# A change to a kernel

A Trainium2 kernel in raw Bass. Each change is traced through the code before it is run; then its result is given, and at the end why.

## The inputs

From the reference program:

~~~python
D_MODEL = 1024
BATCH = 1
SEQ = 512
DEPTH = 2
DEC_BATCH = 1
DEC_SEQ = 32
PAST_LEN = 128
CHUNK = 64
N_MIXERS = 2
N_POOL_LAYERS = (DEPTH + 1) // 2
N_ATTN_LAYERS = DEPTH // 2
POOL_WINDOWS = (2, 4, 8, 16)
N_POOL_GROUPS = 4
POOL_GROUP = D_MODEL // N_POOL_GROUPS
POOL_HIST = max(POOL_WINDOWS) - 1
N_HEADS = 16
HEAD_DIM = D_MODEL // N_HEADS
LEFT_CHUNKS = 8
BAND_CHUNKS = LEFT_CHUNKS + 1
REL_MAX = 256
N_REL = CHUNK + REL_MAX
N_GROUPS = 4
EXPERTS_PER_GROUP = 8
N_EXPERTS = N_GROUPS * EXPERTS_PER_GROUP
TOP_K = 2
D_EXPERT = D_MODEL // 2
MOE_BLOCK = 128
EPS = 1e-6
kernel_name = "streaming_pool_bandattn_hmoe"
f32 = jnp.float32
_drawn_inputs = setup_inputs
def setup_inputs(seed: int = 0) -> dict:
    key = jax.random.key(seed)
    ks = jax.random.split(key, 24)
    def nrm(k, shape, scale):
        return scale * jax.random.normal(k, shape, f32)
    kv_keep = min(LEFT_CHUNKS * CHUNK, PAST_LEN)
    return {
        "x_prompt": nrm(ks[0], (BATCH, SEQ, D_MODEL), 1.0),
        "x_sample": nrm(ks[1], (DEC_BATCH, DEC_SEQ, D_MODEL), 1.0),
        "cache_pool": nrm(ks[2], (N_POOL_LAYERS, DEC_BATCH, POOL_HIST, D_MODEL), 1.0),
        "cache_k": nrm(ks[3], (N_ATTN_LAYERS, DEC_BATCH, kv_keep, N_HEADS, HEAD_DIM), 1.0),
        "cache_v": nrm(ks[4], (N_ATTN_LAYERS, DEC_BATCH, kv_keep, N_HEADS, HEAD_DIM), 1.0),
        "norm_mix": 1.0 + nrm(ks[5], (DEPTH, D_MODEL), 0.02),
        "norm_ffn": 1.0 + nrm(ks[6], (DEPTH, D_MODEL), 0.02),
        "pool_w": nrm(ks[7], (N_POOL_LAYERS, N_POOL_GROUPS, POOL_GROUP, POOL_GROUP), POOL_GROUP ** -0.5),
        "pool_scale": 0.3 + nrm(ks[8], (N_POOL_LAYERS, D_MODEL), 0.05),
        "attn_w_qkv": nrm(ks[9], (N_ATTN_LAYERS, D_MODEL, 3 * D_MODEL), D_MODEL ** -0.5),
        "attn_w_o": nrm(ks[10], (N_ATTN_LAYERS, D_MODEL, D_MODEL), D_MODEL ** -0.5),
        "attn_q_gain": 1.0 + nrm(ks[11], (N_ATTN_LAYERS, HEAD_DIM), 0.02),
        "attn_k_gain": 1.0 + nrm(ks[12], (N_ATTN_LAYERS, HEAD_DIM), 0.02),
        "attn_rel_bias": nrm(ks[13], (N_ATTN_LAYERS, N_HEADS, N_REL), 0.1),
        "moe_w_r1": nrm(ks[14], (DEPTH, D_MODEL, N_GROUPS), D_MODEL ** -0.5),
        "moe_b_r1": nrm(ks[15], (DEPTH, N_GROUPS), 0.01),
        "moe_w_r2": nrm(ks[16], (DEPTH, N_GROUPS, D_MODEL, EXPERTS_PER_GROUP), D_MODEL ** -0.5),
        "moe_b_r2": nrm(ks[17], (DEPTH, N_GROUPS, EXPERTS_PER_GROUP), 0.01),
        "moe_w_gate": nrm(ks[18], (DEPTH, N_EXPERTS, D_MODEL, D_EXPERT), D_MODEL ** -0.5),
        "moe_w_up": nrm(ks[19], (DEPTH, N_EXPERTS, D_MODEL, D_EXPERT), D_MODEL ** -0.5),
        "moe_w_down": nrm(ks[20], (DEPTH, N_EXPERTS, D_EXPERT, D_MODEL), D_EXPERT ** -0.5),
    }
def setup_inputs(seed=0):
    import zlib
    import numpy as np
    out = dict(_drawn_inputs(seed))
    spreads = {}
    factors = {'attn_q_gain': 6.623, 'attn_k_gain': 3.13, 'moe_b_r1': 3.589, 'attn_rel_bias': 2.718}
    for name, (base, spread) in spreads.items():
        noise = np.random.default_rng([zlib.crc32(name.encode()), seed]).standard_normal(out[name].shape)
        drawn = base * np.exp(spread * noise) if base else spread * noise
        out[name] = __import__('jax').numpy.asarray(drawn.astype(out[name].dtype))
    for name, factor in factors.items():
        out[name] = (out[name] * factor).astype(out[name].dtype)
    return out
~~~

## The kernel

This version passes the check below. Parts that the changes do not touch are left out, as marked.

~~~python
from contextlib import ExitStack
import numpy as np
import concourse.bass as bass
from concourse import mybir
P = 128
F32 = mybir.dt.float32
F32R = mybir.dt.float32r
I32 = mybir.dt.int32
ALU = mybir.AluOpType
ACT = mybir.ActivationFunctionType
AX = mybir.AxisListType
EPS = 1e-6
# ... lines 13 to 15 left out
BLK = 64
NEG = -1e30
PAD = 4096.0
# ... lines 19 to 27 left out
        at = sum(x.shape[1] for x in parts)
# ... lines 29 to 42 left out
    tok = np.arange(NT)[None, :] * P + p[:, None]
# ... lines 44 to 58 left out
def encoder(nc, A, O, cols):
    S, D = A["x_prompt"].shape[1:]
    SS = A["x_sample"].shape[1]
    T = S + SS
    NT = -(-T // P)
    ROWS = [P] * (NT - 1) + [SS]
    assert S == (NT - 1) * P and SS == 32 and T == S + SS
    KT = D // P
    NH, HD = A["cache_k"].shape[3:]
    PAIRS = NH // 2
    KEEP = A["cache_k"].shape[2]
    L, NEXP, _, FE = A["moe_w_gate"].shape
    FT = FE // P
    NG = A["moe_w_r1"].shape[2]
    EPG = A["moe_w_r2"].shape[3]
    NR = NG + NEXP
    OVF = (2 * T - 1) // BLK
    NB = NEXP + OVF
    STEPS = -(-T // BLK)
    PW = D // len(POOL_WINDOWS)
    XROWS, YROWS = T, 2 * T
# ... lines 80 to 85 left out
    QKV_PIECES = 3 * D // 512
    xn_dram = [nc.dram_tensor(f"xn{l}", (XROWS, D), F32, kind="Internal").ap() for l in range(L)]
    yb_dram = [nc.dram_tensor(f"yb{l}", (YROWS, D), F32, kind="Internal").ap() for l in range(L)]
    ctx = ExitStack()
    with ctx:
        def sb(name, shape, dt=F32):
            return ctx.enter_context(nc.sbuf_tensor(name, shape, dt))
        def sem(name):
            return ctx.enter_context(nc.semaphore(name))
# ... lines 95 to 102 left out
        nat = sb("nat", [P, NT * D])
        third_at = -(-nc.sbuf_base // 32) * 32
        third_pair = sb("third_pair", [P, 2, KT * T])
        hT_hi = nc.alloc_sbuf_tensor_at("hT_hi", [P, KT, T], F32R, offset=third_at)
        hT_lo = nc.alloc_sbuf_tensor_at("hT_lo", [P, KT, T], F32R, offset=third_at + 4 * KT * T)
        xT = sb("xT", [P, 2, KT * BLK])
        hidT = sb("hidT", [P, FT * BLK])
        qk = sb("qk", [P, 2, KT * T])
        gain = sb("gain", [P, D])
# ... lines 112 to 116 left out
        idx_gather = sb("idx_gather", [BLK, NB], I32)
        idx_scatter = sb("idx_scatter", [BLK, NB], I32)
        slot_gate = sb("slot_gate", [BLK, NB])
        ovf_expert = sb("ovf_expert", [1, OVF], I32)
        ovf_count = sb("ovf_count", [1, 1], I32)
        gcol = [sb(f"gcol{u}", [BLK, 1], I32) for u in range(2)]
        scol = [sb(f"scol{u}", [BLK, 1], I32) for u in range(2)]
        ps = ctx.enter_context(nc.psum_tensor("ps", [P, 8, 512], F32))
        def const(name, rows=P):
            at, n = cols[name]
            return cst[0:rows, at:at + n]
        ident = const("ident")
# ... lines 129 to 136 left out
        rows_h = qk_flat[:, 0:NT * D].rearrange("p (i d) -> p i d", i=NT)
        at = NT * D
# ... lines 139 to 159 left out
        def scratch(where, *shape):
            n = int(np.prod(shape))
            flat = nat[:, :] if where == "nat" else qk_flat
            a = flat[:, taken[where]:taken[where] + n]
            taken[where] += n
            assert taken[where] <= (NT * D if where == "nat" else 2 * KT * T), where
            names = "abcd"[:len(shape)]
            if len(shape) > 1:
                a = a.rearrange(f"p ({' '.join(names)}) -> p {' '.join(names)}", **dict(zip(names, shape)))
            return a
        PT = 2 * NT
        r = {}
        for name in ("m1", "s1", "pg", "kk", "ma", "mb", "dg", "eg", "den", "rden"):
            r[name] = scratch("nat", NT)
        for name in ("gate", "exp", "step", "slot", "blk", "away"):
# ... lines 175 to 181 stand in the diff
        for name in ("l2", "l2b", "eq2", "a0", "a1"):
            r[name] = scratch("nat", NT, EPG)
        r["M"] = scratch("nat", NT, NEXP)
# ... lines 185 to 197 stand in the diff
        kcT = a4[:, 0:PAIRS * KEEP].rearrange("p (c t) -> p c t", c=PAIRS)
        v_cache = a4[:, D:2 * D]
# ... lines 200 to 218 left out
        gain_in = sem("gain_in")
        router_in = per_layer("router_in")
# ... lines 221 to 230 left out
        h_ready = sem("h_ready")
        delta_ps = sem("delta_ps")
        delta_sb = sem("delta_sb")
        pool_y = sem("pool_y")
        x_mixed = per_layer("x_mixed")
        rows_out = sem("rows_out")
        hT_ps = sem("hT_ps")
# ... lines 238 to 253 stand in the diff
        scol_set = per_layer("scol_set")
        gathered = [[sem(f"gathered{l}_{u}") for u in range(2)] for l in range(L)]
# ... lines 256 to 325 left out
        def tok(i):
            return slice(i * P, i * P + ROWS[i])
        def landed(l, s, turn):
            return turn * 16 + 16 * (l * len(range(s, NEXP, BUFFERS)) + 1)
        def f32(a):
            return a.bitcast(F32)
# ... lines 332 to 338 left out
            body(NEXP - 1, 1, NEXP // 2 - 1, NEXP - 1)
        XT_BANK, GU_BANK, HT_BANK, Y_BANK = 0, 1, 2, 3
# ... lines 341 to 348 stand in the diff
        OT_ALL = PAIRS + 1
        def heads_through(t):
# ... lines 351 to 355 left out
        def stat(t, k, n=1):
            at = 8 * (t % 4) + k
            return small[:, at:at + n]
        def transposed_bank(ph, i):
            return QKT_BANK if ph == 2 else 2 * (i % 2)
        block = ctx.enter_context(nc.Block())
        @block.sync
        def _(sp):
            sp.dma_start(cst[:, :], A["consts"]).then_inc(consts_in, 16)
# ... lines 365 to 390 left out
            for l in range(L):
# ... lines 392 to 402 left out
                load_gate(l, 1, 1)
                load_up(l, 1, 1)
# ... lines 405 to 414 stand in the diff
                load_up(l, 3, 0)
                def body(b, turn, s):
# ... lines 417 to 437 left out
                if l == 0:
                    for j in range(ATT_PIECES):
# ... lines 440 to 450 left out
                        src = (wqkv[:, :, j * 512:(j + 1) * 512] if j < QKV_PIECES
                               else wo[:, :, (j - QKV_PIECES) * 512:(j - QKV_PIECES + 1) * 512])
                        sp.dma_start(to, src).then_inc(piece_in[j % SLOTS], 16)
# ... lines 454 to 456 left out
        def _(pool):
# ... lines 458 to 460 left out
            def load_router(l):
                pool.dma_start(rw[:, :, 0:NG], rw1(l)).then_inc(router_in[l], 16)
                for g in range(NG):
                    pool.dma_start(rw[:, :, NG + g * EPG:NG + (g + 1) * EPG], rw2(l, g)).then_inc(router_in[l], 16)
                pool.dma_start(r["bias"][:, 0:NG], A["moe_b_r1"][l:l + 1, :].broadcast_to((P, NG))).then_inc(router_in[l], 16)
                pool.dma_start(r["bias"][:, NG:NR], A["moe_b_r2"][l:l + 1].rearrange("o g e -> o (g e)").broadcast_to((P, NEXP))).then_inc(router_in[l], 16)
# ... lines 467 to 474 stand in the diff
                pool.indirect_dma_start(
                    out=xg[v], out_offset=None, in_=xn_dram[l],
                    in_offset=bass.IndirectOffsetOnAxis(ap=gcol[v][:, :], axis=0),
                    bounds_check=XROWS - 1, oob_is_err=False).then_inc(gathered[l][v], 16)
            def scatter(l, j, v, half, stage):
                if stage >= 2:
                    pool.wait_ge(scattered[l][v], half * 16)
                pool.tensor_copy(scol[v][:, :], idx_scatter[:, bass.ds(j, 1)]).then_inc(scol_set[l], 1)
# ... lines 483 to 490 left out
            def experts(l):
                pool.wait_ge(x_mixed[l], NT)
                if l == 1:
                    pool.wait_ge(v_out, 16 * 2 * NT)
                for u in range(2):
# ... lines 496 to 502 stand in the diff
                    if stage < NEXP - 1:
                        gather(l, b + 1, 1 - par, half + par, stage + 1)
                    if stage >= 2:
                        scatter(l, b - 2, par, half - 1, stage - 2)
# ... lines 507 to 510 left out
                with pool.If(n_ovf > 0):
                    for u in range(2):
                        pool.wait_ge(gathered[l][u], 16 * (NEXP // 2))
                        pool.wait_ge(scattered[l][u], 16 * (NEXP // 2))
                    pool.wait_ge(xT_ps[l], NEXP)
                    with pool.Fori(0, n_ovf) as j:
                        pool.tensor_copy(gcol[0][:, :], idx_gather[:, bass.ds(j + NEXP, 1)]).then_inc(o_col[l], 1)
# ... lines 518 to 593 left out
        def _(act):
            own = [0]
            def link(ins):
                own[0] += 1
                ins.then_inc(act_own, 1)
                act.wait_ge(act_own, own[0])
            def root_mean_square(ph, i, out):
                n = ROWS[i]
                link(act.activation(out, x[0:n, i, :], ACT.Square, accum_out=ssq[0:n, ph, i:i + 1]))
                act.activation(std[0:n, ph, i:i + 1], ssq[0:n, ph, i:i + 1], ACT.Sqrt,
                               bias=const("eps", n), scale=1.0 / D).then_inc(std_ready, 1)
            def split_att(j, quarters=range(QUARTERS)):
                for q in quarters:
# ... lines 607 to 611 left out
                    act.activation(w_hi[:, q, :], ring[:, j % SLOTS, q * QUART:(q + 1) * QUART],
                                   ACT.Copy).then_inc(split_hi, 1)
            def transpose_out(ph, i):
                n = ROWS[i]
                act.wait_ge(hT_ps, (ph - 1) * NT + i + 1)
                b = transposed_bank(ph, i)
                act.activation(hT_hi[:, 0:KT, i * P:i * P + n],
# ... lines 619 to 631 stand in the diff
                if i >= 2:
                    act.wait_ge(pool_y, i - 1)
# ... lines 634 to 667 stand in the diff
            def hidT_out(l, b):
                act.wait_ge(hidT_ps[l], b + 1)
                act.activation(hidT[:, :], ps[:, HT_BANK, 0:FT * BLK], ACT.Copy).then_inc(hidT_sb[l], 1)
            def y_out(l, j, v, half, stage):
# ... lines 672 to 674 left out
                act.activation(yb[v][:, 512:D], ps[BLK:P, Y_BANK, :], ACT.Copy).then_inc(y_hi[l], 1)
            def experts(l):
# ... lines 677 to 693 left out
                with act.If(n_ovf > 0):
                    with act.Fori(0, n_ovf) as j:
                        act.wait_ge(o_xT_ps[l], j + 1)
                        act.activation(xT[:, 0, :], ps[:, XT_BANK, :], ACT.Copy).then_inc(o_xT_sb[l], 1)
                        act.wait_ge(o_used[l], j * 2 + 1)
                        act.activation(silu, ps[BLK:P, GU_BANK, :], ACT.Silu).then_inc(o_silu[l], 1)
                        act.wait_ge(o_hidT_ps[l], j + 1)
# ... lines 701 to 707 stand in the diff
                src = A["attn_q_gain" if k == 0 else "attn_k_gain"]
                act.dma_start(qk_gain[:, k, :], src[0:1, :].broadcast_to((P, HD))).then_inc(qk_gain_in, 16)
# ... lines 710 to 715 left out
            act.dma_start(k_cache_nat, A["cache_k"][0, 0].rearrange("t h d -> t (h d)")).then_inc(k_cache_in, 16)
# ... lines 717 to 730 left out
            def head_roots(m):
# ... lines 732 to 734 left out
                act.activation(qstat[0:n, c + 8:c + 16], qstat[0:n, c:c + 8], ACT.Sqrt,
                               bias=const("eps", n), scale=1.0 / HD).then_inc(q_std, 1)
# ... lines 737 to 746 left out
            for j in range(QKV_PIECES):
# ... lines 748 to 752 left out
                if j == QKV_PIECES - 1:
                    act.wait_ge(split_lo, QUARTERS * (QKV_PIECES - 1))
                    for c in range(2):
                        act.wait_ge(kcT_ps, c + 1)
                        act.activation(kcT[:, 4 * c:4 * c + 4, :],
                                       ps[:, QKT_BANK + c, :].rearrange("p (c t) -> p c t", c=4),
                                       ACT.Copy).then_inc(kcT_sb, 1)
# ... lines 760 to 764 left out
                        head_roots(j * NT + i)
                else:
# ... lines 767 to 773 stand in the diff
                    act.wait_ge(s_biased, heads_through(t - 1) + hd + 1)
                    p = p_sb[t % 4][hd][:, 0:n]
                    act.activation(p, p, ACT.Exp, scale=-1.0, bias=stat(t, hd),
                                   accum_out=stat(t, 2 + hd)).then_inc(p_ready, 1)
            def pT_out(t):
# ... lines 779 to 782 left out
                if t < PROMPT_UNITS:
                    n = unit_keys(t)
                    act.activation(to[:, 0:n], ps[:, PT_BANK, 0:n], ACT.Copy).then_inc(pT_first, 1)
                else:
                    act.activation(to[:, 0:P], ps[:, PT_BANK, 0:P], ACT.Copy)
                    act.activation(to[0:SS, P:2 * P], ps[0:SS, PT_BANK, P:2 * P], ACT.Copy).then_inc(pT_first, 1)
            def oT_out(pr):
                act.wait_ge(o_ps, TILES * (pr + 1))
                act.activation(hT_hi[:, pr, 0:S].rearrange("p (i t) -> p i t", i=TILES),
                               ps[:, OT_BANK + pr % 2, :].rearrange("p (i t) -> p i t", i=TILES)[:, :, ::-1],
                               ACT.Copy).then_inc(oT_hi_sb, 1)
# ... lines 794 to 800 left out
            act.wait_ge(o_ps, UNITS)
            act.activation(hT_hi[:, :, S:T], ps[:, OT_BANK, 0:PAIRS * SS].rearrange("p (c t) -> p c t", c=PAIRS)[:, :, ::-1],
# ... lines 803 to 808 stand in the diff
                dst = O[0][0, i * P:(i + 1) * P, :] if i < NT - 1 else O[1][0]
                act.dma_start(dst, x[0:ROWS[i], i, :]).then_inc(rows_out, 16)
        @block.vector
        def _(dve):
            own = [0]
            def link(ins):
                own[0] += 1
                ins.then_inc(dve_own, 1)
                dve.wait_ge(dve_own, own[0])
            V = nc.vector
            def normalise(ph, i, out, g):
                n = ROWS[i]
                dve.wait_ge(std_ready, ph * NT + i + 1)
                link(V.reciprocal(rstd[0:n, ph, i:i + 1], std[0:n, ph, i:i + 1]))
                V.scalar_tensor_tensor(out=out, in0=x[0:n, i, :], scalar=rstd[0:n, ph, i:i + 1], in1=g[0:n, :],
                                       op0=ALU.mult, op1=ALU.mult).then_inc(h_ready, 1)
            def split_att(j, quarters=range(QUARTERS)):
                for q in quarters:
                    dve.wait_ge(split_hi, QUARTERS * j + q + 1)
                    V.tensor_tensor(w_lo[:, q, :], ring[:, j % SLOTS, q * QUART:(q + 1) * QUART],
                                    f32(w_hi[:, q, :]), ALU.subtract).then_inc(split_lo, 1)
            def transpose_out(ph, i):
                n = ROWS[i]
                b = transposed_bank(ph, i)
                cols_i = slice(i * P, i * P + n)
                dve.wait_ge(hT_hi_sb, (ph - 1) * NT + i + 1)
                V.tensor_tensor(hT_lo[:, 0:KT, cols_i],
                                ps[:, b:b + 2, :].rearrange("p b (c t) -> p (b c) t", c=4)[:, :, 0:n],
                                f32(hT_hi[:, 0:KT, cols_i]), ALU.subtract).then_inc(hT_sb, 1)
            dve.wait_ge(pool_gain_in, 16)
# ... lines 839 to 844 stand in the diff
                b = 4 + 2 * (i % 2)
                link(V.tensor_tensor(y_tmp[0:n, :], ps[0:n, b:b + 2, :].rearrange("p b c -> p (b c)"),
                                     pool_scale[0:n, :], ALU.mult))
# ... lines 848 to 853 stand in the diff
                ph = 1 + 2 * l
                lg = r["logit"]
                if l == 0:
                    dve.wait_ge(rows_out, 32)
# ... lines 858 to 875 stand in the diff
                sg = (P, NT, NG)
                se = (P, NT, EPG)
                sx = (P, NT, NEXP)
                link(V.reduce_max(r["m1"], l1, AX.X))
                ins = V.tensor_tensor(r["d1"], l1, bc(r["m1"], sg, 2), ALU.subtract)
                ins.then_inc(route_exp_in, 1)
# ... lines 882 to 891 left out
                src = r["l2"]
                for k in range(2):
# ... lines 894 to 899 left out
                    if k == 0:
                        link(V.scalar_tensor_tensor(out=r["l2b"], in0=r["a0"], scalar=NEG, in1=r["l2"],
                                                    op0=ALU.mult, op1=ALU.add))
                        src = r["l2b"]
                V.tensor_tensor(r["dg"], r["mb"], r["ma"], ALU.subtract).then_inc(route_exp_in, 1)
                for k in range(2):
                    a4 = r[f"a{k}"].unsqueeze(2).broadcast_to((P, NT, NG, EPG))
                    ins = V.tensor_tensor(r["A"][:, k, :, :].rearrange("p i (g e) -> p i g e", g=NG), a4, oh4, ALU.mult)
# ... lines 908 to 920 left out
                link(V.tensor_tensor(r["gate"][:, 0:NT], r["pg"], r["rden"], ALU.mult))
                link(V.tensor_tensor(r["gate"][:, NT:PT], r["gate"][:, 0:NT], r["eg"], ALU.mult))
# ... lines 923 to 928 left out
                V.tensor_tensor(tmp[:, 0, :, :].rearrange("p (k i) e -> p k i e", k=2), r["A"],
                                bc(ranks, (P, 2, NT, NEXP), 1), ALU.mult)
# ... lines 931 to 933 left out
                link(V.tensor_tensor(r["offs"], r["incl"], r["extra"], ALU.subtract))
                link(V.tensor_tensor(tmp[:, 1, :, :], chosen_rows, bc(r["offs"], sp, 1), ALU.mult))
# ... lines 936 to 946 left out
                link(V.scalar_tensor_tensor(out=r["away"], in0=r["step"], scalar=0.0, in1=r["away"],
                                            op0=ALU.is_equal, op1=ALU.mult))
                link(V.tensor_tensor(r["blk"], r["blk"], r["away"], ALU.add))
                so, sn, s4 = (P, PT, BLK), (P, PT, NB), (P, 2, NT, NB)
                tb = r["tmp2"][:, 0:PT * NB].rearrange("p (m b) -> p m b", m=PT)
# ... lines 952 to 969 stand in the diff
                link(V.reduce_sum(r["extra"][:, 0:OVF], ta, AX.X))
# ... lines 971 to 979 stand in the diff
                    dve.wait_ge(scattered[l][v], half * 16)
                V.tensor_copy(yb[v][:, 0:512], ps[0:BLK, Y_BANK, :]).then_inc(y_lo[l], 1)
            def gated(j):
                return V.scalar_tensor_tensor(out=hidden, in0=silu, scalar=slot_gate[:, bass.ds(j, 1)],
# ... lines 984 to 1002 left out
            def combine(l, i):
                n = ROWS[i]
                rows = yc[i % len(yc)]
                dve.wait_ge(yc_in[i], 16 * (l + 1))
                link(V.tensor_tensor(rows[0:n, 0:D], rows[0:n, 0:D], rows[0:n, D:2 * D], ALU.add))
                V.tensor_tensor(x[0:n, i, :], x[0:n, i, :], rows[0:n, 0:D], ALU.add).then_inc(x_done[l], 1)
                dve.wait_ge(x_done[l], i + 1)
# ... lines 1010 to 1016 stand in the diff
                if 1 <= t <= NT:
                    normalise(2, t - 1, rows_h[0:ROWS[t - 1], t - 1, :], gain)
# ... lines 1019 to 1049 left out
            def biased(t):
# ... lines 1051 to 1061 left out
                for hd in range(unit_heads(t)):
                    bias = (bias_pair[t // TILES % 2][:, hd, 512 - n:512] if t < PROMPT_UNITS
# ... lines 1064 to 1100 left out
            for hf in range(2):
                if hf == 1:
                    split_att(QKV_PIECES + 1, [QUARTERS - 1])
                for i in range(NT):
# ... lines 1105 to 1107 left out
                    ins = V.tensor_tensor(x[0:n, i, hf * 512:(hf + 1) * 512], x[0:n, i, hf * 512:(hf + 1) * 512],
                                          ps[0:n, m % RAW_BANKS, :], ALU.add)
                    ins.then_inc(x_mixed[1] if hf == 1 else x_half, 1)
# ... lines 1111 to 1115 left out
        def _(pe):
            mm = nc.tensor.matmul
            def split_product(out, x_hi, x_lo, w_h, w_l, start, stop):
                mm(out, x_hi, w_h, start=start, stop=False)
                mm(out, x_lo, w_h, start=False, stop=False)
                return mm(out, x_hi, w_l, start=False, stop=stop)
            def transposes(ph, i):
                n = ROWS[i]
# ... lines 1124 to 1132 stand in the diff
                last.then_inc(hT_ps, 1)
            pe.wait_ge(consts_in, 16)
            pe.wait_ge(bands_in, 16)
            def deltas(i):
                n = ROWS[i]
                pe.wait_ge(h_ready, i + 1)
                if i >= 2:
# ... lines 1140 to 1145 stand in the diff
                    band = gain[:, (2 * g + (i == 0)) * P:(2 * g + (i == 0) + 1) * P]
                    last = mm(out, pool_h[0:n, i, c * P:(c + 1) * P], band[0:n, 0:n], start=True, stop=True,
# ... lines 1148 to 1152 left out
                last.then_inc(delta_ps, 1)
            deltas(0)
            pe.wait_ge(pool_maps_in, 32)
            for i in range(NT):
                if i + 1 < NT:
                    deltas(i + 1)
# ... lines 1159 to 1164 stand in the diff
                    for k in range(2):
                        last = mm(out, dT[i % 2][:, 2 * g + k, 0:n], band_w[:, 2 * g + k, :], start=(k == 0), stop=(k == 1))
# ... lines 1167 to 1190 stand in the diff
                   skip_group_check=True)
                for i in range(NT):
                    behind = ps[:, 0, (i + 1) * NEXP:(NT + 1) * NEXP].rearrange("p (k e) -> p k e", e=NEXP)
# ... lines 1194 to 1205 stand in the diff
                    last = nc.tensor.transpose(ps[:, XT_BANK, k * BLK:(k + 1) * BLK], src[:, k, :], ident[0:BLK, 0:BLK])
                return last
            def gate_up(buf, gate, up):
                for k in range(KT):
                    at = slice(k * 512, (k + 1) * 512)
                    rows = xT[:, buf, k * BLK:(k + 1) * BLK]
# ... lines 1212 to 1214 left out
            def down(slot):
                for k in range(FT):
                    rows = hidT[:, k * BLK:(k + 1) * BLK]
                    at = k * D
# ... lines 1219 to 1221 left out
            def hidden_transposes():
                src = hidden.rearrange("s (p k) -> s k p", k=FT)
# ... lines 1224 to 1226 left out
            def experts(l):
# ... lines 1228 to 1241 left out
                def body(b, par, half, s, turn, stage):
# ... lines 1243 to 1249 left out
                    if stage < NEXP - 1:
                        pe.wait_ge(gathered[l][1 - par], (half + par) * 16 + 16)
                        pe.sem_inc(wait_carrier, 1)
# ... lines 1253 to 1261 stand in the diff
                turns = (NEXP - 1 - BLOCKS_PEELED) // SIX
                with pe.Fori(0, turns) as it:
# ... lines 1264 to 1289 left out
            def qk_transposes(m):
# ... lines 1291 to 1295 left out
                for c in range(4):
                    out = ps[:, QKT_BANK + m % 2, 128 * c:128 * c + n]
                    src = qn[m % NT][0:n, 128 * c:128 * (c + 1)]
# ... lines 1299 to 1304 left out
            def token_quarter(m, i, q):
                n = ROWS[i]
                for kk in range(KT // QUARTERS):
                    k = q * KT // QUARTERS + kk
                    at = slice(kk * 512, (kk + 1) * 512)
# ... lines 1310 to 1463 left out
def kernel(**inputs):
# ... lines 1465 to 1476 left out
    B, S, D = inputs["x_prompt"].shape
    SS = inputs["x_sample"].shape[1]
    T = S + SS
    NEXP = inputs["moe_w_gate"].shape[1]
    NG, _, EPG = inputs["moe_w_r2"].shape[1:]
# ... lines 1482 to 1487 left out
    NH, HD = inputs["cache_k"].shape[3:]
# ... lines 1489 to 1495 left out
~~~

## The check

Each version is built for the chip and then run in the instruction-level simulator with its race detector on. The run must end, and the outputs must be finite and agree with the reference within bounds. A version can fail by a data race, a semaphore race, a deadlock, NaN or inf, wrong values, a read of memory that it has not written, or a refusal by the build. The simulator fills memory that was never written with NaN and refuses most reads of bytes that still belong to an earlier tile. The race detector takes semaphore waits and drains, with what follows from them, as order. Queue order serves between TensorE's matmuls and transposes, except in the row-tile case below; on another engine it does not order a compute instruction's write after an earlier compute instruction's read, whatever the distance. It also counts as data races, when nothing orders them, two engines on one PSUM bank and 32-partition quadrant, reads included; two matmuls from different row tiles of one tiling mode into one bank and quadrant; and two Pool instructions in which different Q7 cores both read or both write the same 16 partitions, the cores being counted from each operand's start partition. A wait on an engine's compute instruction covers its earlier compute instructions. Most reads of SBUF or PSUM bytes last written under another tensor's name are refused, padding included.

## Change 1, to the kernel above

~~~diff
--- before.py
+++ after.py
@@ -175,7 +175,8 @@
             r[name] = scratch("nat", PT)
         r["pos_off"] = scratch("nat", 2, PT)
         r["A"] = scratch("nat", 2, NT, NEXP)
-        r["V"] = scratch("nat", 2, NT, 3, NB)
+        r["Vt"] = scratch("nat", 2, NT, NB)
+        r["Vr"] = scratch("nat", 2, NT, 2, NB)
         r["logit"] = scratch("nat", NT, NR)
         for name in ("d1", "e1", "eq1", "oh1"):
             r[name] = scratch("nat", NT, NG)
@@ -185,13 +186,20 @@
         for name in ("extra", "incl", "offs"):
             r[name] = scratch("nat", NEXP)
         r["S"] = scratch("qk", PT, BLK)
-        r["logT"] = scratch("qk", T)
         r["tmp"] = scratch("qk", max(2 * PT * NEXP, NEXP * STEPS, OVF * NEXP))
         r["tmp2"] = scratch("qk", max(PT * NB, OVF * NEXP))
         r["bias"] = sb("router_bias", [P, NR])[:, :]
         rw = sb("rw", [P, KT, NR])
-        rw_hi = sb("rw_hi", [P, KT, NR], F32R)[:, :, :]
-        rw_lo = sb("rw_lo", [P, KT, NR], F32R)[:, :, :]
+        ffn_gain = sb("ffn_gain", [P, D])
+        hT_route = third_pair[:, 0, :].rearrange("p (k t) -> p k t", k=KT)
+        xT_flat = xT[:, :, :].rearrange("p u n -> p (u n)")
+        early_rows = third_pair[:, 1, :]
+        def route_row(l, i):
+            if l == 0:
+                a = early_rows[:, i * D:(i + 1) * D] if i < NT - 1 else xT_flat
+            else:
+                a = rows_h[:, i, :]
+            return a[0:ROWS[i], :]
         a4 = ring[:, 1, :]
         a5 = ring[:, 2, :]
         k_cache_nat = gain[:, :]
@@ -238,16 +246,14 @@
         hT_hi_sb = sem("hT_hi_sb")
         hT_sb = sem("hT_sb")
         xn_stored = per_layer("xn_stored")
-        rw_hi_sb = sem("rw_hi_sb")
-        rw_sb = sem("rw_sb")
-        logT_ps = sem("logT_ps")
-        logT_sb = sem("logT_sb")
+        ffn_gain_in = sem("ffn_gain_in")
         logit_ps = sem("logit_ps")
         route_exp_in = sem("route_exp_in")
         route_exp = sem("route_exp")
         chosen = sem("chosen")
         ranks_ps = sem("ranks_ps")
         slots_ready = sem("slots_ready")
+        tokens_ps = sem("tokens_ps")
         table_ps = sem("table_ps")
         table_sb = sem("table_sb")
         gcol_set = per_layer("gcol_set")
@@ -341,8 +347,7 @@
         S_BANK, PT_BANK, OT_BANK = 0, 4, 6
         RAW_BANKS, QKT_BANK = 6, 6
         QK_TILES = [(0, 1), (2, 3), (4,)]
-        LOGT_BANK, LOGIT_BANK = 4, 6
-        LOGIT_TILES = [(0, 2), (2, NT)]
+        LOGIT_BANK, TOKENS_BANK, TABLE_BANK = 6, 1, 3
         TILES = NT - 1
         PROMPT_UNITS = PAIRS * TILES
         UNITS = PROMPT_UNITS + GROUPS
@@ -405,10 +410,11 @@
                 sp.wait_ge(hT_ps, (2 * l + 1) * NT)
                 sp.wait_ge(xn_stored[l], 16 * NT)
                 load_down(l, 1, 1)
-                sp.wait_ge(logT_ps, 2 * (l + 1))
+                sp.wait_ge(logit_ps, 2 * (l + 1))
                 load_gate(l, 2, 2)
                 load_up(l, 2, 2)
                 sp.wait_ge(table_sb, l + 1)
+                sp.wait_ge(gathered[l][0], 16)
                 load_down(l, 2, 2)
                 sp.wait_ge(gu_ps, l * NEXP + 1)
                 load_gate(l, 3, 0)
@@ -467,8 +473,10 @@
             def gather(l, j, v, half, stage):
                 if stage >= 2:
                     pool.wait_ge(gathered[l][v], half * 16)
-                pool.tensor_copy(gcol[v][:, :], idx_gather[:, bass.ds(j, 1)]).then_inc(gcol_set[l], 1)
+                if stage == 2:
+                    pool.wait_ge(table_sb, l + 1)
                 if stage >= 2:
+                    pool.tensor_copy(gcol[v][:, :], idx_gather[:, bass.ds(j, 1)]).then_inc(gcol_set[l], 1)
                     pool.wait_ge(xT_ps[l], j - 1)
                 pool.wait_ge(gcol_set[l], j + 1)
                 pool.sem_inc(wait_carrier, 1)
@@ -496,7 +504,6 @@
                     last = pool.memset(xg[u], 0.0)
                 last.then_inc(zeroed, 1)
                 pool.wait_ge(zeroed, l + 2)
-                pool.wait_ge(table_sb, l + 1)
                 pool.wait_ge(xn_stored[l], 16 * NT)
                 gather(l, 0, 0, 0, 0)
                 def body(b, par, half, stage):
@@ -619,13 +626,14 @@
                                ps[:, b:b + 2, :].rearrange("p b (c t) -> p (b c) t", c=4)[:, :, 0:n],
                                ACT.Copy).then_inc(hT_hi_sb, 1)
             act.wait_ge(consts_in, 16)
+            act.dma_start(ffn_gain[:, :], A["norm_ffn"][0:1, :].broadcast_to((P, D))).then_inc(ffn_gain_in, 16)
             for i in range(NT):
                 act.wait_ge(x_in[i], 16)
                 root_mean_square(0, i, pool_h[0:ROWS[i], i, :])
             act.wait_ge(h_ready, NT)
             act.dma_start(O[2][0, 0], pool_h[P - HIST:P, NT - 2, :]).then_inc(rows_out, 16)
             act.dma_start(O[3][0, 0], pool_h[SS - HIST:SS, NT - 1, :]).then_inc(rows_out, 16)
-            for i in range(NT):
+            def delta_out(i):
                 n = ROWS[i]
                 act.wait_ge(delta_ps, i + 1)
                 b = 2 * (i % 2)
@@ -634,34 +642,47 @@
                 act.activation(dT[i % 2][:, :, 0:n],
                                ps[:, b:b + 2, :].rearrange("p b (c t) -> p (b c) t", c=4)[:, :, 0:n],
                                ACT.Copy).then_inc(delta_sb, 1)
-            act.dma_start(gain[:, :], A["norm_ffn"][0:1, :].broadcast_to((P, D))).then_inc(gain_in, 16)
-            def route_rows(l):
+            def row_squares(l, i):
+                act.wait_ge(x_mixed[l], i + 1)
+                root_mean_square(1 + 2 * l, i, route_row(l, i))
+            def store_row(l, i):
+                act.wait_ge(h_ready, (1 + 2 * l) * NT + i + 1)
+                act.dma_start(xn_dram[l][i * P:i * P + ROWS[i], :], route_row(l, i)).then_inc(xn_stored[l], 16)
+            def first_chunks(l, i):
+                n = ROWS[i]
                 ph = 1 + 2 * l
-                act.wait_ge(router_in[l], 16 * (NG + 3))
-                act.activation(rw_hi, rw[:, :, :], ACT.Copy).then_inc(rw_hi_sb, 1)
-                for i in range(NT + 1):
-                    if i < NT:
-                        act.wait_ge(x_mixed[l], i + 1)
-                        if i == 0 and l == 0:
-                            act.wait_ge(x_mixed[0], NT)
-                        root_mean_square(ph, i, rows_h[0:ROWS[i], i, :])
-                    if i > 0:
-                        k = i - 1
-                        act.wait_ge(h_ready, ph * NT + k + 1)
-                        act.dma_start(xn_dram[l][k * P:k * P + ROWS[k], :],
-                                      rows_h[0:ROWS[k], k, :]).then_inc(xn_stored[l], 16)
-                        transpose_out(ph, k)
-                if l == 0:
-                    act.dma_start(gain[:, :], A["norm_mix"][1:2, :].broadcast_to((P, D))).then_inc(gain_in, 16)
-                for g, (first, end) in enumerate(LOGIT_TILES):
-                    act.wait_ge(logT_ps, l * 2 + g + 1)
-                    at = slice(first * P, min(end * P, T))
-                    act.activation(r["logT"][0:NR, at], ps[0:NR, LOGT_BANK + g, 0:at.stop - at.start],
-                                   ACT.Copy).then_inc(logT_sb, 1)
+                act.wait_ge(hT_ps, (ph - 1) * NT + i + 1)
+                act.activation(hT_route[:, 0:KT // 2, i * P:i * P + n],
+                               ps[:, transposed_bank(ph, i), :].rearrange("p (c t) -> p c t", c=4)[:, :, 0:n],
+                               ACT.Copy).then_inc(hT_hi_sb, 1)
+            def route_exps(l):
                 act.wait_ge(route_exp_in, l * 2 + 1)
                 act.activation(r["e1"], r["d1"], ACT.Exp).then_inc(route_exp, 1)
                 act.wait_ge(route_exp_in, l * 2 + 2)
                 act.activation(r["eg"], r["dg"], ACT.Exp).then_inc(route_exp, 1)
+            delta_out(0)
+            for i in range(NT):
+                if i >= 1:
+                    row_squares(0, i - 1)
+                if i + 1 < NT:
+                    delta_out(i + 1)
+                if i >= 2:
+                    store_row(0, i - 2)
+                    first_chunks(0, i - 2)
+            act.wait_ge(delta_ps, NT)
+            act.dma_start(gain[:, :], A["norm_mix"][1:2, :].broadcast_to((P, D))).then_inc(gain_in, 16)
+            for i in range(NT - 1, NT + 1):
+                if i < NT:
+                    row_squares(0, i)
+                store_row(0, i - 1)
+                first_chunks(0, i - 1)
+            def route_rows(l):
+                for i in range(NT + 1):
+                    if i < NT:
+                        row_squares(l, i)
+                    if i > 0:
+                        store_row(l, i - 1)
+                        first_chunks(l, i - 1)
             def xT_out(l, b, u):
                 act.wait_ge(xT_ps[l], b + 1)
                 act.activation(xT[:, u, :], ps[:, XT_BANK, :], ACT.Copy).then_inc(xT_sb[l], 1)
@@ -701,7 +722,7 @@
                         act.activation(hidT[:, :], ps[:, HT_BANK, 0:FT * BLK], ACT.Copy).then_inc(o_hidT_sb[l], 1)
                         act.wait_ge(o_used[l], j * 2 + 2)
                         act.activation(yb[0][:, 512:D], ps[BLK:P, Y_BANK, :], ACT.Copy).then_inc(o_y[l], 1)
-            route_rows(0)
+            route_exps(0)
             experts(0)
             split_att(0)
             for k in range(2):
@@ -767,7 +788,7 @@
                     for i in range(NT):
                         v_out_of_ps((j - QKV_PIECES + 2) * NT + i)
                 split_att(j + 1, [QUARTERS - 1])
-            act.dma_start(gain[:, :], A["norm_ffn"][1:2, :].broadcast_to((P, D))).then_inc(gain_in, 16)
+            act.dma_start(ffn_gain[:, :], A["norm_ffn"][1:2, :].broadcast_to((P, D))).then_inc(ffn_gain_in, 16)
             def weights(t):
                 n = unit_keys(t)
                 for hd in range(unit_heads(t)):
@@ -803,6 +824,7 @@
                            ACT.Copy).then_inc(oT_hi_sb, 1)
             split_att(QKV_PIECES + 1)
             route_rows(1)
+            route_exps(1)
             experts(1)
             for i in range(NT):
                 act.wait_ge(x_done[1], i + 1)
@@ -839,6 +861,17 @@
             for i in range(NT):
                 normalise(0, i, pool_h[0:ROWS[i], i, :], pool_gain)
             dve.wait_ge(pool_maps_in, 32)
+            def row_normalised(l, i):
+                if i == 0:
+                    dve.wait_ge(ffn_gain_in, 16 * (l + 1))
+                normalise(1 + 2 * l, i, route_row(l, i), ffn_gain)
+            def last_chunks(l, i):
+                n = ROWS[i]
+                ph = 1 + 2 * l
+                dve.wait_ge(hT_ps, (ph - 1) * NT + i + 1)
+                V.tensor_copy(hT_route[:, KT // 2:KT, i * P:i * P + n],
+                              ps[:, transposed_bank(ph, i) + 1, :].rearrange("p (c t) -> p c t", c=4)[:, :, 0:n]
+                              ).then_inc(hT_sb, 1)
             for i in range(NT):
                 n = ROWS[i]
                 dve.wait_ge(pool_y, i + 1)
@@ -848,6 +881,13 @@
                 ins = V.tensor_tensor(x[0:n, i, :], x[0:n, i, :], y_tmp[0:n, :], ALU.add)
                 ins.then_inc(x_mixed[0], 1)
                 dve.wait_ge(x_mixed[0], i + 1)
+                if i + 1 < NT:
+                    if i >= 1:
+                        last_chunks(0, i - 1)
+                    row_normalised(0, i)
+            last_chunks(0, NT - 2)
+            row_normalised(0, NT - 1)
+            last_chunks(0, NT - 1)
             def bc(a, shape, axis):
                 return a.unsqueeze(axis).broadcast_to(shape)
             def route(l):
@@ -858,18 +898,17 @@
                 else:
                     dve.wait_ge(v_out, 16 * 2 * NT)
                 link(V.memset(lg, 0.0))
-                dve.wait_ge(rw_hi_sb, l + 1)
-                V.tensor_tensor(rw_lo, rw[:, :, :], f32(rw_hi), ALU.subtract).then_inc(rw_sb, 1)
-                dve.wait_ge(gain_in, 16 * (2 * l + 1))
-                for i in range(NT + 1):
-                    if i < NT:
-                        normalise(ph, i, rows_h[0:ROWS[i], i, :], gain)
-                    if i:
-                        transpose_out(ph, i - 1)
-                dve.wait_ge(logit_ps, l + 1)
+                if l == 1:
+                    for i in range(NT + 1):
+                        if i < NT:
+                            row_normalised(l, i)
+                        if i:
+                            last_chunks(l, i - 1)
+                dve.wait_ge(logit_ps, 2 * l + 1)
                 full = NT - 1
                 V.tensor_tensor(lg[:, 0:full, :], ps[:, LOGIT_BANK, 0:full * NR].rearrange("p (i c) -> p i c", c=NR),
                                 bc(r["bias"], (P, full, NR), 1), ALU.add)
+                dve.wait_ge(logit_ps, 2 * l + 2)
                 link(V.tensor_tensor(lg[0:SS, full, :], ps[0:SS, LOGIT_BANK, full * NR:NT * NR], r["bias"][0:SS, :],
                                      ALU.add))
                 l1 = lg[:, :, 0:NG]
@@ -952,18 +991,23 @@
                 link(V.tensor_tensor(tb, bc(r["blk"], sn, 2), bc(const("iota_block"), sn, 1), ALU.is_equal))
                 V.tensor_tensor(r["S"], bc(r["slot"], so, 2), bc(const("iota_slot"), so, 1), ALU.is_equal)
                 tb4 = tb.rearrange("p (k i) b -> p k i b", k=2)
-                for c, val in enumerate((const("token").unsqueeze(1).broadcast_to((P, 2, NT)),
-                                         const("row").rearrange("p (k i) -> p k i", k=2),
-                                         r["gate"].rearrange("p (k i) -> p k i", k=2))):
-                    ins = V.tensor_tensor(r["V"][:, :, :, c, :], tb4, bc(val, s4, 3), ALU.mult)
-                link(ins)
+                V.tensor_tensor(r["Vt"], tb4, bc(const("token").unsqueeze(1).broadcast_to((P, 2, NT)), s4, 3),
+                                ALU.mult).then_inc(slots_ready, 1)
+                V.tensor_tensor(r["Vr"][:, :, :, 0, :], tb4, bc(const("row").rearrange("p (k i) -> p k i", k=2), s4, 3),
+                                ALU.mult)
+                V.tensor_tensor(r["Vr"][:, :, :, 1, :], tb4, bc(r["gate"].rearrange("p (k i) -> p k i", k=2), s4, 3),
+                                ALU.mult).then_inc(slots_ready, 1)
+                dve.wait_ge(tokens_ps, l + 1)
+                for u in range(2):
+                    V.tensor_scalar(gcol[u][:, :], ps[0:BLK, TOKENS_BANK, u:u + 1], PAD, None,
+                                    ALU.add).then_inc(gcol_set[l], 1)
+                V.tensor_scalar(idx_gather[:, :], ps[0:BLK, TOKENS_BANK, 0:NB], PAD, None, ALU.add)
+                dve.wait_ge(slots_ready, 2 * l + 2)
                 so = (P, OVF, NEXP)
                 ta = r["tmp"][:, 0:OVF * NEXP].rearrange("p (b e) -> p b e", e=NEXP)
                 tb = r["tmp2"][:, 0:OVF * NEXP].rearrange("p (b e) -> p b e", e=NEXP)
                 iota_o = bc(const("iota_block")[:, 0:OVF], so, 2)
-                ins = V.tensor_tensor(ta, iota_o, bc(r["offs"], so, 1), ALU.is_ge)
-                ins.then_inc(slots_ready, 1)
-                dve.wait_ge(slots_ready, l + 1)
+                V.tensor_tensor(ta, iota_o, bc(r["offs"], so, 1), ALU.is_ge)
                 link(V.tensor_tensor(tb, iota_o, bc(r["incl"], so, 1), ALU.is_lt))
                 link(V.tensor_tensor(ta, ta, tb, ALU.mult))
                 link(V.tensor_tensor(ta, ta, bc(const("iota_expert"), so, 1), ALU.mult))
@@ -971,9 +1015,8 @@
                 link(V.tensor_copy(ovf_expert[0:1, :], r["extra"][0:1, 0:OVF]))
                 V.tensor_copy(ovf_count[0:1, :], r["incl"][0:1, NEXP - 1:NEXP])
                 dve.wait_ge(table_ps, l + 1)
-                V.tensor_scalar(idx_gather[:, :], ps[0:BLK, 1, 0:NB], PAD, None, ALU.add)
-                V.tensor_scalar(idx_scatter[:, :], ps[0:BLK, 1, NB:2 * NB], PAD, None, ALU.add)
-                V.tensor_copy(slot_gate[:, :], ps[0:BLK, 1, 2 * NB:3 * NB]).then_inc(table_sb, 1)
+                V.tensor_scalar(idx_scatter[:, :], ps[0:BLK, TABLE_BANK, 0:NB], PAD, None, ALU.add)
+                V.tensor_copy(slot_gate[:, :], ps[0:BLK, TABLE_BANK, NB:2 * NB]).then_inc(table_sb, 1)
             def y_out(l, j, v, half, stage):
                 dve.wait_ge(y_ps, j + (l * NEXP + 1))
                 if stage >= 2:
@@ -1010,7 +1053,7 @@
             route(0)
             experts(0)
             split_att(0)
-            dve.wait_ge(gain_in, 32)
+            dve.wait_ge(gain_in, 16)
             for t in range(NT + 2):
                 if t < NT:
                     combine(0, t)
@@ -1124,9 +1167,11 @@
                 pe.wait_ge(h_ready, ph * NT + i + 1)
                 behind = 1 if ph == 2 else 2
                 if i >= behind:
+                    pe.wait_ge(hT_hi_sb, (ph - 1) * NT + i - behind + 1)
                     pe.wait_ge(hT_sb, (ph - 1) * NT + i - behind + 1)
                 b = transposed_bank(ph, i)
-                src = rows_h[0:n, i, :].rearrange("p (c k) -> p k c", k=KT)
+                row = rows_h[0:n, i, :] if ph == 2 else route_row(ph // 2, i)
+                src = row.rearrange("p (c k) -> p k c", k=KT)
                 for k in range(KT):
                     last = nc.tensor.transpose(ps[:, b + k // 4, 128 * (k % 4):128 * (k % 4) + n],
                                                src[:, k, :], ident[0:n, 0:n])
@@ -1140,6 +1185,9 @@
                     pe.wait_ge(delta_sb, i - 1)
                 if i == NT - 1:
                     pe.wait_ge(hist_in, 16)
+                if i >= 4:
+                    pe.wait_ge(hT_hi_sb, i - 3)
+                    pe.wait_ge(hT_sb, i - 3)
                 for c in range(KT):
                     g = c * P // PW
                     out = ps[:, 2 * (i % 2) + c // 4, 128 * (c % 4):128 * (c % 4) + n]
@@ -1159,6 +1207,8 @@
                 n = ROWS[i]
                 pe.wait_ge(delta_sb, i + 1)
                 if i >= 2:
+                    transposes(1, i - 2)
+                if i >= 2:
                     pe.wait_ge(x_mixed[0], i - 1)
                 for g in range(len(POOL_WINDOWS)):
                     out = ps[0:n, 4 + 2 * (i % 2) + g // 2, PW * (g % 2):PW * (g % 2 + 1)]
@@ -1167,24 +1217,35 @@
                 last.then_inc(pool_y, 1)
             def route(l):
                 ph = 1 + 2 * l
-                pe.wait_ge(x_mixed[l], NT)
-                transposes(ph, 0)
-                for i in range(1, NT):
+                def logits(i):
+                    n = ROWS[i]
+                    pe.wait_ge(hT_hi_sb, (ph - 1) * NT + i + 1)
+                    pe.wait_ge(hT_sb, (ph - 1) * NT + i + 1)
+                    for k in range(KT):
+                        last = mm(ps[0:n, LOGIT_BANK, i * NR:(i + 1) * NR], hT_route[:, k, tok(i)], rw[:, k, :],
+                                  start=(k == 0), stop=(k == KT - 1))
+                    if i >= NT - 2:
+                        last.then_inc(logit_ps, 1)
+                pe.wait_ge(router_in[l], 16 * (NG + 3))
+                if l == 0:
+                    pe.wait_ge(x_mixed[0], NT - 1)
+                    for i in range(NT - 2):
+                        logits(i)
+                    first = NT - 2
+                else:
+                    pe.wait_ge(x_mixed[l], NT)
+                    transposes(ph, 0)
+                    transposes(ph, 1)
+                    logits(0)
+                    transposes(ph, 2)
+                    logits(1)
+                    first = NT - 2
+                for i in range(first, NT):
                     transposes(ph, i)
-                pe.wait_ge(rw_sb, l + 1)
-                for g, (first, end) in enumerate(LOGIT_TILES):
-                    pe.wait_ge(hT_sb, (ph - 1) * NT + end)
-                    at = slice(first * P, min(end * P, T))
-                    for k in range(KT):
-                        last = split_product(ps[0:NR, LOGT_BANK + g, 0:at.stop - at.start], rw_hi[:, k, :],
-                                             rw_lo[:, k, :], hT_hi[:, k, at], hT_lo[:, k, at], k == 0, k == KT - 1)
-                    last.then_inc(logT_ps, 1)
-                for i in range(NT):
-                    n = ROWS[i]
-                    pe.wait_ge(logT_sb, l * 2 + 1 + (i >= LOGIT_TILES[1][0]))
-                    last = nc.tensor.transpose(ps[0:n, LOGIT_BANK, i * NR:(i + 1) * NR], r["logT"][0:NR, tok(i)],
-                                               ident[0:NR, 0:NR])
-                last.then_inc(logit_ps, 1)
+                    if i == first and l == 1:
+                        logits(first - 1)
+                logits(NT - 2)
+                logits(NT - 1)
                 pe.wait_ge(chosen, l + 1)
                 M = r["M"]
                 mm(ps[:, 0, 0:NT * NEXP], const("before"), M.rearrange("p i e -> p (i e)"), start=True, stop=True,
@@ -1194,12 +1255,15 @@
                     last = mm(behind, const("ones"), M[:, i, :].unsqueeze(1).broadcast_to((P, NT - i, NEXP)),
                               start=False, stop=True, skip_group_check=True)
                 last.then_inc(ranks_ps, 1)
-                pe.wait_ge(slots_ready, l + 1)
-                table_rows = r["V"].rearrange("p k i c b -> p (k i) (c b)")
-                for m in range(PT):
-                    last = mm(ps[0:BLK, 1, 0:3 * NB], r["S"][:, m, :], table_rows[:, m, :],
-                              start=(m == 0), stop=(m == PT - 1))
-                last.then_inc(table_ps, 1)
+                def table(out, rows):
+                    for m in range(PT):
+                        last = mm(out, r["S"][:, m, :], rows[:, m, :], start=(m == 0), stop=(m == PT - 1))
+                    return last
+                pe.wait_ge(slots_ready, 2 * l + 1)
+                table(ps[0:BLK, TOKENS_BANK, 0:NB], r["Vt"].rearrange("p k i b -> p (k i) b")).then_inc(tokens_ps, 1)
+                pe.wait_ge(slots_ready, 2 * l + 2)
+                table(ps[0:BLK, TABLE_BANK, 0:2 * NB],
+                      r["Vr"].rearrange("p k i c b -> p (k i) (c b)")).then_inc(table_ps, 1)
             def block_transposes(u):
                 src = xg[u].rearrange("s (c k) -> s k c", k=KT)
                 for k in range(KT):
@@ -1253,9 +1317,9 @@
                         block_transposes(1 - par).then_inc(xT_ps[l], 1)
                     if stage:
                         down_block(b - 1, (s - 1) % BUFFERS, turn - (s == 0), stage - 1)
-                pe.wait_ge(table_sb, l + 1)
                 pe.wait_ge(gathered[l][0], 16)
                 block_transposes(0).then_inc(xT_ps[l], 1)
+                pe.wait_ge(table_sb, l + 1)
                 for b in range(BLOCKS_PEELED):
                     body(b, b % 2, b // 2, b % BUFFERS, b // BUFFERS, b)
                 SIX = 2 * BUFFERS
~~~

### Trace

1. The hunks, in order.
   - Scratch: `V` splits into `Vt` and `Vr`, and `logT` goes.
   - `rw_hi` and `rw_lo` go. `ffn_gain` comes, with views `hT_route` and `early_rows` of `third_pair`, `xT_flat` of `xT`, and `route_row`.
   - Semaphores: `rw_hi_sb`, `rw_sb`, `logT_ps`, `logT_sb` go; `ffn_gain_in`, `tokens_ps` come.
   - Banks: `LOGIT_BANK, TOKENS_BANK, TABLE_BANK = 6, 1, 3`.
   - SP: waits on `logit_ps` 2(l+1) and on `gathered[l][0]` 16.
   - Pool: `gather` copies `gcol` only from stage 2; the early `table_sb` wait moves to stage 2.
   - ACT: layer 0 routing interleaves with the mixer; `first_chunks`, `row_squares`, `store_row`, `route_exps`.
   - DVE: `row_normalised`, `last_chunks`, two logit waits, `gcol` written from PSUM, table split.
   - PE: transposes inside the mixer loop, direct fp32 logits per tile, two table products, `table_sb` wait after the first block transposes.

2. Sizes. T = 544, NT = 5, ROWS = [128,128,128,128,32], KT = 8, NR = 36. `Vt` plus `Vr` holds 2·NT·3·NB elements, as `V` did. `early_rows` has 4352 columns and uses 4096. `xT_flat` has 2·512 = 1024 = D. The new gain costs 4096 bytes per partition against 2·8·36·4 = 2304 freed. Growth is 1792 bytes; the total is not printed.

3. Does a `third_pair` read meet bytes under another name? In layer 1, attention wrote `hT_hi` there. `first_chunks` writes chunks 0–3 and `last_chunks` chunks 4–7 for columns `i*P:i*P+n`, under `third_pair`, and `logits(i)` reads exactly those columns after both waits. Every byte read is rewritten first. The layer 1 overwrite follows `hT_ps` from transposes that PE issues after the last output products on `hT_hi`, so it is ordered. Where the mixer's other buffers lie is in left-out lines.

4. Do the mixer's banks collide? Deltas and transposes share banks 0–1 (even i) and 2–3 (odd i). PE's trip i=2 runs `deltas(3)`, waits `delta_sb` 3, then runs `transposes(1,0)` in banks 0–1, which `delta_out(2)` has emptied. Trip 3: `deltas(4)` is behind `hT_hi_sb` 1 and `hT_sb` 1, so tile 0 has been copied out; `transposes(1,1)` in banks 2–3 follows `delta_sb` 4. Trip 4: `transposes(1,2)` waits both counts at 1. In `route`, `transposes(1,3)` waits for 2 and `transposes(1,4)` for 3. Within a transposed pair, ACT reads bank b and DVE bank b+1, which are different banks.

5. Can that interleave stall? DVE's `last_chunks(0,0)` at i=1 needs `hT_ps` 1, from PE trip 2. That needs `delta_sb` 3, so ACT's `row_squares(0,0)` (`x_mixed` 1) and `delta_out(2)`; DVE gave `x_mixed` 1 at i=0. It also needs `h_ready` 6, given at the end of DVE's i=0. PE's `deltas(4)` needs ACT's `first_chunks(0,0)`, which follows `delta_out(3)` and `store_row(0,0)`, and DVE's `last_chunks(0,0)`; both can run. The later trips follow the same pattern, and no cycle shows.

6. Do the `gcol` writers order? DVE makes `gcol_set` 1 and 2. Pool waits for 1 at j=0 and 2 at j=1. At j=2 Pool first waits `gathered[l][0]` 16, then `table_sb`, copies `gcol[0]` and makes 3. `idx_gather` is written by DVE before `table_sb`'s increment, and a wait on a compute instruction covers the engine's earlier compute instructions. Closed.

7. Does moving PE's `table_sb` wait uncover `slot_gate` or bank 0? PE still waits `table_sb` before any `body`. The early `block_transposes(0)` writes bank 0, whose rank readers on DVE precede the `slots_ready` increments PE has waited for. The token table sits in bank 1 and the rest in bank 3, so DVE reading bank 1 does not meet PE writing bank 3. Ordered.

8. The weight loads: SP's wait on `logit_ps` 2(l+1) comes after all five `logits`, and `xn_stored` 16·NT covers the stored rows, so `hT_route` and `early_rows` are free when the next load is allowed.

9. The logits in bank 6. At layer 0, tiles 1 and 3 of the pool products use banks 6–7; PE waits `x_mixed[0]` NT−1 = 4 before `logits(0)`, and DVE has read tile 3 by then. Tile 4 uses banks 4–5. That entry closes.

10. Does DVE read bank 6 while PE still writes it? PE ends with `logits(NT - 2)` then `logits(NT - 1)`. Inside, `if i >= NT - 2: last.then_inc(logit_ps, 1)`, so `logits(3)` makes the count 1 and `logits(4)` makes it 2 (layer 0). DVE does `dve.wait_ge(logit_ps, 2 * l + 1)`, that is 1, then adds from `ps[:, LOGIT_BANK, 0:full * NR]`: bank 6, partitions 0–127, columns 0–143. Only afterwards does it wait for `2 * l + 2`.

11. What does PE do meanwhile? `logits(4)` writes `ps[0:32, LOGIT_BANK, 144:180]`: bank 6, quadrant 0. The columns are disjoint, yet the quadrant overlaps partitions 0–31 of DVE's read. Could a wait hold PE behind DVE's add? The only waits in `logits(4)` are `hT_hi_sb` and `hT_sb` at 5·(ph−1)+5. The fifth `hT_sb` comes from `last_chunks(0,4)`, which DVE issues before the `logit_ps` wait, so neither wait depends on the add. PE's next wait on later DVE work is `chosen`, after `logits(4)`.

12. Could the order run the other way? DVE's wait for 1 is met by `logits(3)` alone, so it does not imply completion of `logits(4)`. The eight matmuls of tile 4 and the DVE add are unordered both ways. The Trainium skill's PSUM page says guarding goes by bank and quadrant, not by address: a TensorE write against a VectorE read there collides even at disjoint columns. Layer 1 repeats it with counts 3 and 4.

13. Weighing: buffers, counts and the gather path close on the printed lines. The bank 6 overlap is structural, since no wait orders DVE's first logit add against tile 4's matmuls, and the detector counts it whatever the timing. It comes in layer 0, before any output is compared. The forecast is a data race in PSUM.

Verdict before the run: it fails with a data race (chance of passing: 4 in 100).

### Result

The version failed with a data race.

~~~text
PsumBankConflict: PSUM bank conflict (core 0): DVE READ(ps) and the earlier PE WRITE(ps) both use PSUM bank 6, partitions 0-31, and nothing orders them: the earlier instruction is PE instruction #192 and engine DVE is only synchronized with PE instructions through #184.
Prior Instruction I-3505 :  PE Matmult out=[dt.float32@ps_set+3216:[[4096, 32], [1, 36]]] in=[dt.float32@rw_set+252:[[288, 128], [1, 36]], dt.float32@third_pair_set+4320:[[8704, 128], [1, 32]]] start_tensor_calc=False stop_tensor_calc=True tile_size=(128, 32) tile_position=(0, 0)  update:S[logit_ps]++1
Current Instruction I-2033 : DVE TensorTensor wait:S[logit_ps]>=1 out=[dt.float32@nat_set+3938:[[5120, 128], [1, 144]]] in=[dt.float32@ps_set+3072:[[4096, 128], [1, 144]], dt.float32@router_bias_set:[[36, 128], [0, 4], [1, 36]]] op=AluOpType.add 
~~~

## Trying a fix

Steps 10 to 12 found this fault. The DVE add that waits for `logit_ps` at 1 reads bank 6; the matmul that raises it to 2, PE instruction #192, writes bank 6, partitions 0-31, while DVE is synchronized only through #184. Moving tile 4 to bank 7 keeps the early first add.

~~~diff
--- before.py
+++ after.py
@@ -348,5 +348,5 @@
         RAW_BANKS, QKT_BANK = 6, 6
         QK_TILES = [(0, 1), (2, 3), (4,)]
-        LOGIT_BANK, TOKENS_BANK, TABLE_BANK = 6, 1, 3
+        LOGIT_BANK, LAST_LOGIT_BANK, TOKENS_BANK, TABLE_BANK = 6, 7, 1, 3
         TILES = NT - 1
         PROMPT_UNITS = PAIRS * TILES
@@ -910,5 +910,5 @@
                                 bc(r["bias"], (P, full, NR), 1), ALU.add)
                 dve.wait_ge(logit_ps, 2 * l + 2)
-                link(V.tensor_tensor(lg[0:SS, full, :], ps[0:SS, LOGIT_BANK, full * NR:NT * NR], r["bias"][0:SS, :],
+                link(V.tensor_tensor(lg[0:SS, full, :], ps[0:SS, LAST_LOGIT_BANK, full * NR:NT * NR], r["bias"][0:SS, :],
                                      ALU.add))
                 l1 = lg[:, :, 0:NG]
@@ -1223,5 +1223,6 @@
                     pe.wait_ge(hT_sb, (ph - 1) * NT + i + 1)
                     for k in range(KT):
-                        last = mm(ps[0:n, LOGIT_BANK, i * NR:(i + 1) * NR], hT_route[:, k, tok(i)], rw[:, k, :],
+                        bank = LAST_LOGIT_BANK if i == NT - 1 else LOGIT_BANK
+                        last = mm(ps[0:n, bank, i * NR:(i + 1) * NR], hT_route[:, k, tok(i)], rw[:, k, :],
                                   start=(k == 0), stop=(k == KT - 1))
                     if i >= NT - 2:
~~~

The first add now reads bank 6 while tile 4's matmuls write bank 7, and the second add reads bank 7 only after `logit_ps` 2l+2. In layer 0 the `x_mixed[0]` wait for 4 covers DVE's read of tile 3's pool product in bank 7. In layer 1 the attention copies out of bank 7 likely precede the output products. No count or SBUF size changes. The risk is a later fault, since the run stopped in layer 0. Chance of passing: 82 in 100.

The patched version passed the check.

The pass confirms that with tile 4's logits in bank 7 the reported pair no longer conflicts, and that no further fault shows in either layer; the patched version was not run on a chip. The patch cures the fault in both layers, since `logits` and `route` serve both. It adds no wait and keeps the early first add; its price is a second PSUM bank for logits. The forecast's "likely" about the layer 1 copies out of bank 7 rested partly on left-out lines.

## Why change 1 failed

The deciding rule, in the Trainium skill's PSUM page, is that two engines are kept apart by bank and quadrant, not by address. Before the change, one `logit_ps` wait came after all the logit writes, and that protected both adds.

On a chip the failing version is open to harm too: the page measured a TensorE write against a VectorE read at disjoint columns as `PSUM_COLLISION`, with mostly wrong read data.

The trace in hindsight. The forecast of the trace was right. Steps 10 to 12 hold and decided it: they rule out a wait in either direction between tile 4's matmuls and DVE's first add.

Steps 3 and 8 lean on left-out lines for buffer placement and load targets, and step 2 leaves the space total open. The pass of the patched version settles these doubts for the simulator check, and those of steps 4 to 7. The trace named no second fault, and the run of the patched version showed none.

To carry over. When one completion count is split so that a reader on another engine may start before the last matmuls, check whether those matmuls still write the PSUM bank and quadrant being read, even at disjoint columns.
